# Macaron block: gated FFNs around gated delta-rule and state-space token mixing

A Trainium2 kernel in Tile, and a series of changes to it. Each change is traced through the code, then its result is given.

The kernel takes one sequence of 1024 tokens through a gated FFN, a mixer of eight gated delta-rule heads and sixteen state-space heads, a second FFN and a final norm. Large products split fp32 operands into `F32R` high and low parts, and three TensorE matmuls per operand pair accumulate in PSUM; many products also use a seven-product block scheme. While the first FFN runs, the generator `win_units` prepares seven weight units per chunk and stores them in the DRAM tiles `wu_scr`. Heads 0 to 3 project directly from `hhi` and `hlo`, and heads 4 to 7 read their units back through `unit_load`. Waits between engines and DMAs follow from the reads and writes of each tile, and a slot passes to the next tile of its tag when all accesses to the former tile are done.

## The inputs

The reference program's inputs, by name, type and shape:

~~~text
x: float32 [1, 1024, 1024]
ffn1_norm: float32 [1, 1024]
ffn1_w_gate: float32 [1, 1024, 2816]
ffn1_w_up: float32 [1, 1024, 2816]
ffn1_w_down: float32 [1, 2816, 1024]
mix_norm: float32 [1, 1024]
w_in: float32 [1, 1024, 6688]
gdn_conv_w: float32 [1, 4, 3072]
gdn_a_log: float32 [1, 8]
gdn_dt_bias: float32 [1, 8]
gdn_norm_w: float32 [1, 128]
ssm_conv_w: float32 [1, 4, 1536]
ssm_conv_b: float32 [1, 1536]
ssm_a_log: float32 [1, 16]
ssm_dt_bias: float32 [1, 16]
ssm_d: float32 [1, 16]
ssm_norm_w: float32 [1, 1024]
w_out: float32 [1, 2048, 1024]
ffn2_norm: float32 [1, 1024]
ffn2_w_gate: float32 [1, 1024, 2816]
ffn2_w_up: float32 [1, 1024, 2816]
ffn2_w_down: float32 [1, 2816, 1024]
final_norm: float32 [1024]
~~~

## The kernel

This version passes the check below. Parts that the changes do not touch are left out, as marked.

~~~python
from contextlib import ExitStack, nullcontext
import numpy as np
import concourse.bacc as bacc
import concourse.bass as bass
import concourse.tile as tile
from concourse import bass_utils, mybir
from concourse._compat import with_exitstack
from concourse.masks import make_identity
F32 = mybir.dt.float32
F32R = mybir.dt.float32r
I32 = mybir.dt.int32
BF16 = mybir.dt.bfloat16
AF = mybir.ActivationFunctionType
ALU = mybir.AluOpType
AX = mybir.AxisListType
PSUM = bass.MemoryType.PSUM
DRAM = bass.MemoryType.DRAM
P = 128
L = 1024
D = 1024
NB = L // P
NK = D // P
D_FF = 2816
NF2 = D_FF // 256
EPS = 1e-6
GH = 8
SH = 16
NG = GH + SH
DOWN_STEPS = [(i, min(2, NF2 - i)) for i in range(0, NF2, 2)]
COL_Q, COL_K, COL_V, COL_GZ = 0, 1024, 2048, 3072
COL_BA = 4096
COL_SZ = 4112
COL_XS = 5136
COL_B = 6160
COL_C = 6416
COL_DT = 6672
NEG = -1.0e30
# ... lines 38 to 44 left out
):
    nc = tc.nc
    V, A, G, T = nc.vector, nc.scalar, nc.gpsimd, nc.tensor
    ps = ctx.enter_context(tc.tile_pool(name="ps", bufs=1, space=PSUM))
    dram = ctx.enter_context(tc.tile_pool(name="dram", bufs=1, space=DRAM))
    const = ctx.enter_context(tc.tile_pool(name="const", bufs=1))
    wp = ctx.enter_context(tc.tile_pool(name="wp", bufs=2))
    ha = ctx.enter_context(tc.tile_pool(name="ha", bufs=1, reuse_waits="tile"))
    PS_BUFS = {"pj": 3, "mx": 2, "sc": 2, "oo": 1}
    def psum(tag):
        return ps.tile([P, 512], F32, name="ps_" + tag, tag=tag, bufs=PS_BUFS[tag])
    x_v = x[0].rearrange("(b p) d -> p b d", p=P)
    out_v = out[0].rearrange("(b p) d -> p b d", p=P)
    x_scr = dram.tile([P, NB, D], F32, name="x_scr")
    z_scr = [dram.tile([P, L], F32, name=f"z_scr{i}") for i in range(GH)]
    hid_scr = [{(m, i): dram.tile([P, c, 512], F32, name=f"hid_scr{n}_{m}_{i}")
                for m in range(1, 8) for i, c in DOWN_STEPS} for n in range(2)]
    g_scr = dram.tile([NG, L], F32, name="g_scr")
    wu_scr = [dram.tile([P, 7, 2, 512], F32, name=f"wu_scr{i}") for i in range(2 * (GH - 4))]
    t_scr = {m: dram.tile([P, 2, 4, 512], F32, name=f"t_scr{m}") for m in (4, 5, 6, 7)}
    mix_scr = [dram.tile([P, NB, 256], F32, name=f"mix_scr{i}") for i in range(4)]
    ssm_scr = [dram.tile([P, 2, L], F32, name=f"ssm_scr{i}") for i in range(4)]
    ident = const.tile([P, P], F32, name="ident")
    make_identity(nc, ident)
    triu = const.tile([P, P], F32, name="triu")
    G.memset(triu, 1.0)
    G.affine_select(out=triu, in_=triu, compare_op=ALU.is_ge, fill=0.0, base=0,
                    pattern=[[1, P]], channel_multiplier=-1)
    ones = const.tile([P, P], F32, name="ones")
    G.memset(ones, 1.0)
    cols = const.tile([P, 96 + 48 + 12 + 9 + 24], F32, name="cols")
# ... lines 76 to 80 left out
    def load_cols(pool):
        st = pool.tile([96, P], F32, name="colst", tag="q")
        st2 = pool.tile([93, P], F32, name="colst2", tag="q")
# ... lines 84 to 94 left out
    def rsqrt_into(pool, y, v, tag):
# ... lines 96 to 98 left out
        t = pool.tile([P, n], F32, name="rs_t", tag=tag)
# ... lines 100 to 103 left out
    def mm3(o, wh, wl, mh, ml, first, last):
        T.matmul(o, lhsT=wh, rhs=mh, start=first, stop=False)
        T.matmul(o, lhsT=wh, rhs=ml, start=False, stop=False)
        T.matmul(o, lhsT=wl, rhs=mh, start=False, stop=last)
    def wsplit(pool, st, tag):
        sh = list(st.shape)
        hi = pool.tile(sh, F32R, name="whi" + tag, tag="whi" + tag)
        lo = pool.tile(sh, F32R, name="wlo" + tag, tag="wlo" + tag)
        for j in range(2):
            if sh[1] < NK:
                n = sh[1] // 2
                sl = (slice(None), slice(j * n, (j + 1) * n))
            else:
                sl = (slice(None), slice(None), slice(j * P, (j + 1) * P))
            A.copy(out=hi[sl], in_=st[sl])
            V.tensor_tensor(out=lo[sl], in0=st[sl], in1=hi[sl].bitcast(F32), op=ALU.subtract)
        return hi, lo
    def load_cols_w(w, c0, c1=None):
        st = wp.tile([P, NK, 256], F32, name="wst", tag="wst")
# ... lines 123 to 129 left out
    def load_rows_w(pool, w, r0, tag):
        st = wp.tile([P, 2, D], F32, name="wst", tag="wst")
        nc.sync.dma_start(out=st, in_=w[r0:r0 + 256].rearrange("(c p) d -> p c d", p=P))
        return wsplit(pool, st, tag)
    def blocks(pool, name):
        t = [pool.tile([P, D], F32, name=name, tag=f"x{b}") for b in range(NB)]
        return t
    def rms_stats(pool, xt, b0, nb, junk):
        ss = pool.tile([P, nb], F32, name="ss")
        for i in range(nb):
            A.activation(out=junk, in_=xt[b0 + i], func=AF.Square, accum_out=ss[:, i:i + 1])
        v = pool.tile([P, nb], F32, name="ssv")
        V.tensor_scalar(out=v, in0=ss, scalar1=1.0 / D, scalar2=EPS, op0=ALU.mult, op1=ALU.add)
        r = pool.tile([P, nb], F32, name="rstd")
        rsqrt_into(pool, r, v, "rst")
        return r
    def normalise(half, pool, xt, tags=None, jtag=None):
        junk = (pool.tile([P, D], BF16, name="junk", tag="q") if jtag is None else
                ha.tile([P, D], BF16, name="junk", tag=jtag))
        r = rms_stats(pool, xt, half * 4, 4, junk)
        xns = []
        for i in range(4):
# ... lines 152 to 154 left out
            else:
                if i % 2 == 0:
                    xn2 = hbp[0].tile([P, 2, D], F32, name="xn", tag=tags[i // 2])
# ... lines 158 to 164 left out
    def normalise_pairs(pool, xt, jtag):
        junk = ha.tile([P, 2, D], BF16, name="junk2", tag=jtag)
        sums = [pool.tile([P, 2], F32, name="ss") for _ in range(2)]
# ... lines 168 to 172 left out
        for i in range(2):
            v = pool.tile([P, 2], F32, name="ssv")
            V.tensor_scalar(out=v, in0=sums[i], scalar1=1.0 / D, scalar2=EPS, op0=ALU.mult, op1=ALU.add)
            r = pool.tile([P, 2], F32, name="rstd")
# ... lines 177 to 182 left out
    def transposed(xns, k):
        pt = psum("sc")
        for i in range(4):
            T.transpose(pt[:, i * P:(i + 1) * P], xns[i][:, k * P:(k + 1) * P], ident)
        return pt
    hbp = []
    def new_ht():
        return ([ha.tile([P, 2, L], F32R, name="hhi", tag=f"h{i}") for i in range(4)],
                [ha.tile([P, 2, L], F32R, name="hlo", tag=f"h{i + 4}") for i in range(4)])
    def hsl(h, k, s):
        return h[k // 2][:, k % 2, s]
    def norm_ht(half, xns, wcol, hhi, hlo):
        ts = slice(half * 512, (half + 1) * 512)
        for k in range(NK):
# ... lines 197 to 201 left out
    def split2(hi, lo, src):
        return (A.copy(out=hi, in_=src),
                V.tensor_tensor(out=lo, in0=src, in1=hi.bitcast(F32), op=ALU.subtract))
    def split(hi, lo, src):
        return split2(hi, lo, src)[1]
    B_TAGS = {2: (ha, "h0", "h1"), 4: (ha, "h2", "h3"), 7: (ha, "h4", "h5"), 6: (ha, "h6", "h7"),
              3: (None, "b0", "b1"), 1: (None, "b2", "b3"), 5: (None, "b4", "b5")}
    def b_op(H, m):
        if m not in H:
            pool, th, tl = B_TAGS[m]
            pool = pool or hbp[0]
            H[m] = (pool.tile([P, 4, 512], F32R, name=f"bh{m}", tag=th),
                    pool.tile([P, 4, 512], F32R, name=f"bl{m}", tag=tl))
        return H[m]
    def b_first(pool, x0, wcol, H, r11):
        for k in range(4):
            A.mul(out=r11[:, k], in_=transposed(x0, k), mul=wcol[:, k:k + 1])
            split(b_op(H, 2)[0][:, k], b_op(H, 2)[1][:, k], r11[:, k])
            t = pool.tile([P, 512], F32, name="bs4", tag="q")
# ... lines 221 to 223 left out
    def b_second(pool, x0, x1, wcol, H, r11, r22, between):
        def operand(m, k, f):
            t = pool.tile([P, 512], F32, name="bs", tag="q")
            f(t)
            return split2(b_op(H, m)[0][:, k], b_op(H, m)[1][:, k], t)
        def scaled(pt, kx, other, op):
            return lambda t: V.scalar_tensor_tensor(out=t, in0=pt, scalar=wcol[:, kx:kx + 1], in1=other,
                                                    op0=ALU.mult, op1=op)
# ... lines 232 to 245 left out
    A_GROUPS = ((3, 2, 1, 5), (4, 7, 6))
    def a_load(w, p):
        raw = wp.tile([P, NK, 256], F32, name="wst", tag="wst")
        nc.sync.dma_start(out=raw, in_=w.rearrange("(k p) c -> p k c", p=P)[:, :, p * 256:(p + 1) * 256])
        return raw
    def a_ops(pool, *prods):
        hi = wp.tile([P, 4, 4, P], F32R, name="ah", tag="whi")
        lo = wp.tile([P, 4, 4, P], F32R, name="al", tag="wlo")
        for i, (raw, m, ops) in enumerate(prods):
            a11, a12 = raw[:, 0:4, 0:P], raw[:, 4:8, 0:P]
            a21, a22 = raw[:, 0:4, P:2 * P], raw[:, 4:8, P:2 * P]
            v = {3: a11, 4: a22, 2: (a21, a22, ALU.add), 1: (a11, a22, ALU.add), 5: (a11, a12, ALU.add),
                 7: (a12, a22, ALU.subtract), 6: (a21, a11, ALU.subtract)}[m]
            if isinstance(v, tuple):
                t = pool.tile([P, 4, P], F32, name="as", tag="q")
                V.tensor_tensor(out=t, in0=v[0], in1=v[1], op=v[2])
                v = t
            last = split2(hi[:, i], lo[:, i], v)
            ops[m] = hi[:, i], lo[:, i]
        return last
    A_START = (((0, 2), (0, 4), (1, 2), (1, 4)), ((0, 3), (1, 3), (0, 6), (1, 6)),
               ((0, 5), (1, 5), (0, 7), (1, 7)), ((0, 1), (1, 1)))
    def a_start(pool, raws, ops, n):
        a_ops(pool, *((raws[j], m, ops[j]) for j, m in A_START[n]))
    def prod(H, bank, ops, m, first):
        (wh, wl), (bh, bl) = ops[m], H[m]
        for k in range(4):
            a, z = first and k == 0, k == 3
            T.matmul(bank, lhsT=wh[:, k], rhs=bh[:, k], start=a, stop=False, skip_group_check=True)
            T.matmul(bank, lhsT=wh[:, k], rhs=bl[:, k], start=False, stop=False, skip_group_check=True)
            T.matmul(bank, lhsT=wl[:, k], rhs=bh[:, k], start=False, stop=z, skip_group_check=True)
    def open_bank(H, st, c, m, t, tag=None):
        bank = st[c] = psum(tag or {"c12": "pj", "c21": "mx", "c11": "pj", "c22": "oo"}[c])
        prod(H, bank, st, m, True)
        if t is not None:
            A.copy(out=t, in_=bank)
            st[f"m{m}"] = t
    def first_products(pool, H, ops):
        for st in ops:
            open_bank(H, st, "c21", 2, pool.tile([P, 512], F32, name="m2f"))
            prod(H, st["c21"], st, 4, False)
        for st in ops:
            open_bank(H, st, "c12", 3, pool.tile([P, 512], F32, name="m3", tag="q"))
    def gate_up_all(pool, H, w_gate, w_up, scr, raws, ops, last, work, tail, side):
        todo = [(p, w) for p in range(NF2) for w in (w_gate, w_up)]
        loads = todo[4:]
        def wtile(gate, name):
            return work.tile([P, 512], F32, name=name, tag="sg" if gate else "mu", bufs=8 if gate else 3)
        def next_load():
            raws.pop(0)
            if loads:
                pn, wn = loads.pop(0)
                raws.append(a_load(wn, pn))
# ... lines 299 to 306 left out
        def gated(o, bank, j):
            if j == 0:
                return A.activation(out=o, in_=bank, func=AF.Silu)
            return V.tensor_tensor(out=o, in0=bank, in1=o, op=ALU.mult)
# ... lines 311 to 345 left out
        for i, (p, w) in enumerate(todo):
# ... lines 347 to 350 left out
            if i + 1 < len(todo):
                nxt.append({})
            def prep(grp):
                for _ in range(2 if i % 8 == 7 else 1):
                    next(side, None)
                if nxt:
                    made = a_ops(pool, *((raws[0], m, nxt[0]) for m in A_GROUPS[grp]))
                    if i == 2 and grp == 0:
                        first_hid(made)
                elif tail:
                    tail.pop(0)()
                if raws and grp == 1:
                    next_load()
            def wt(name):
                return wtile(gate, name)
            open_bank(H, st, "c12", 3, pool.tile([P, 512], F32, name="m3", tag="q"))
# ... lines 367 to 397 left out
    HID_OPS = {1: (0, 3, ALU.add), 2: (2, 3, ALU.add), 3: (0,), 4: (3,), 5: (0, 1, ALU.add),
               6: (2, 0, ALU.subtract), 7: (1, 3, ALU.subtract)}
    W_OPS = {1: (0, 3, ALU.add), 2: (0,), 3: (1, 3, ALU.subtract), 4: (2, 0, ALU.subtract), 5: (3,),
             6: (0, 1, ALU.add), 7: (2, 3, ALU.add)}
    DOWN_ORDER = (3, 2, 5, 4, 1, 6, 7)
    BANKS_A, BANKS_B = ("pj", "pj", "pj", "oo"), ("sc", "sc", "mx", "mx")
    def hid_store(work, scr, p, *blk):
        for m in DOWN_ORDER:
            x, *y = HID_OPS[m]
            t = blk[x]
            if y:
                t = work.tile([P, 512], F32, name="hs", tag="hs", bufs=5)
# ... lines 410 to 412 left out
    class Down:
# ... lines 414 to 421 left out
        def block(self, m, blk, i, n, raw):
            first, tags = {0: (2, ("h3", "h4", "h5")), 3: (3, ("h0", "h1", "h2"))}.get(blk, (None, None))
            if first is None or m == 7:
                t = raw[:, 0:n]
            else:
                if m == first and i % 4 == 0:
                    self.keep[blk, i // 4] = ha.tile([P, 2, 2, 512], F32, name=f"keep{blk}", tag=tags[i // 4])
# ... lines 429 to 433 left out
        def prep(self):
            if self.cnt % 2:
                next(self.side, None)
            if not self.todo:
                return
            m, i, n = self.todo.pop(0)
            c, self.cnt = self.cnt, self.cnt + 1
            raw = wp.tile([P, 2, 2, 512], F32, name="wst", tag="wst")
            x, *y = W_OPS[m]
            src = self.block(m, x, i, n, raw[:, 0])
            other = self.block(m, y[0], i, n, raw[:, 1]) if y else None
            hraw = hbp[0].tile([P, 2, 512], F32, name="hraw", tag=f"b{3 + c % 3}")
            nc.sync.dma_start(out=hraw[:, 0:n], in_=self.scr[m, i])
            if y:
                V.tensor_tensor(out=raw[:, 0, 0:n], in0=src, in1=other, op=y[1])
                src = raw[:, 0, 0:n]
            w = wp.tile([P, 2, 2, 512], F32R, name="wd", tag=("whi", "wlo")[c % 2])
            th = "b3" if self.tail > 3 and not self.todo else f"b{c % 3}"
            h = hbp[0].tile([P, 2, 2, 512], F32R, name="hid", tag=th)
            split(h[:, 0, 0:n], h[:, 1, 0:n], hraw[:, 0:n])
            self.last = split(w[:, 0, 0:n], w[:, 1, 0:n], src)
            self.ready.append((h, w, n))
    def down_all(dtmp, xt, x_src, dn, before_last, first_done, early, done):
        def temps(name, pool, tags):
            ts = [pool.tile([P, 2, 512], F32, name=name, tag=tag) for tag in tags]
            return [ts[i // 2][:, i % 2] for i in range(4)]
        def product(bank, h, w, n, i, first, last):
            bs = slice(i * P, (i + 1) * P)
            for k in range(n):
# ... lines 463 to 467 left out
        def acc(o, bank, other=None, scale=0.5):
            V.scalar_tensor_tensor(out=o, in0=bank, scalar=scale, in1=o if other is None else other,
                                   op0=ALU.mult, op1=ALU.add)
        def half(ts):
            return [xt[4 - 4 * (ts // 2) + i][:, ts % 2 * 512:(ts % 2 + 1) * 512] for i in range(4)]
# ... lines 473 to 528 left out
    win = w_in[0]
    w_seq = []
    for un in range(4):
        if un % 2 == 0:
            w_seq.append((COL_B + un // 2 * P, COL_C + un // 2 * P))
        w_seq.append((COL_XS + un * 256, None))
        w_seq.append((COL_SZ + un * 256, None))
    for h in range(4):
        w_seq.append((COL_Q + h * P, COL_K + h * P))
        w_seq.append((COL_V + h * P, COL_GZ + h * P))
    w_ready = []
    def prefetch():
        if w_seq:
            w_ready.append(load_cols_w(win, *w_seq.pop(0)))
    def next_w():
        w = w_ready.pop(0)
        prefetch()
        return w
    NESTED, UP_CHUNKS = 4, 6
    IN_ORDER = (1, 6, 2, 7, 5, 3, 4)
    win_v = win.rearrange("(k p) c -> p k c", p=P)
    def win_units(raws, chunks):
        for c in chunks:
            raw = raws.tile([P, 2, NK, P], F32, name="wraw")
            for j, c0 in enumerate(((COL_Q, COL_K), (COL_V, COL_GZ))[c % 2]):
                nc.sync.dma_start(out=raw[:, j], in_=win_v[:, :, c0 + (c // 2 + NESTED) * P:c0 + (c // 2 + NESTED + 1) * P])
            a11, a12, a21, a22 = (raw[:, j, 4 * i:4 * i + 4].rearrange("p k c -> p (k c)")
                                  for j in range(2) for i in range(2))
            def unit(m, src):
                parts = [raws.part(dt) for dt in (F32R, F32R)]
                split(*parts, src)
                for i, t in enumerate(parts):
                    nc.sync.dma_start(out=wu_scr[c][:, IN_ORDER.index(m), i], in_=t.bitcast(F32))
            def summed(x, y, op):
                t = raws.tmp.tile([P, 512], F32, name="wsum", tag="m2f")
                V.tensor_tensor(out=t, in0=x, in1=y, op=op)
                return t
            yield
            unit(1, a11)
            yield
            unit(2, a12)
            yield
            unit(4, a22)
            s1 = summed(a21, a22, ALU.add)
            yield
            unit(5, s1)
            yield
            s2 = summed(s1, a11, ALU.subtract)
            unit(6, s2)
            yield
            unit(3, summed(a12, s2, ALU.subtract))
            yield
            unit(7, summed(a11, a21, ALU.subtract))
    class RawPool:
        def __init__(self, pool, tmp, parts):
            self.pool, self.tmp, self.parts = pool, tmp, parts
        def tile(self, shape, dt, name):
            return self.pool.tile(shape, dt, name=name)
        def part(self, dt):
            if self.parts:
                return self.pool.tile([P, 512], dt, name="wunit", bufs=4)
            return self.tmp.tile([P, 512], dt, name="wunit", tag="q")
    gates_w = []
    def load_gates_w():
        gw = wp.tile([P, NK, 64], F32R, name="gw", tag="wst")
        gates_w.append(gw)
        st = wp.tile([P, NK, 32], F32, name="gst", tag="wst")
# ... lines 596 to 600 left out
    def ffn_pools(c):
        hbp[:] = [c.enter_context(tc.tile_pool(name="hb", bufs=1, reuse_waits="tile"))]
        return c.enter_context(tc.tile_pool(name="np", bufs=1, reuse_waits="tile"))
    class NormPool:
        def __init__(self, pool):
            self.pool = pool
        def tile(self, shape, dt, name, tag=None, bufs=None):
            tag = tag or name
            return self.pool.tile(shape, dt, name=name, tag=tag, bufs=bufs or (4 if tag == "q" else 2))
    def start_rest(pool, H, w_gate, w_up, raws, ops):
        def f(n):
            if n == 0:
                first_products(pool, H, ops)
            a_start(pool, raws, ops, 2 + n)
            if n == 1:
                raws[:] = [a_load(w, 1) for w in (w_gate, w_up)]
        return f
    def gate_up_phase(n, npool, H, w_gate, w_up, w_down, raws, ops, last):
        dn = Down(w_down, hid_scr[n], (2, 4)[n])
        with tc.tile_pool(name=f"work{n}", bufs=1, side="right", reuse_waits="tile") as work:
            with tc.tile_pool(name=f"side{n}", bufs=1, reuse_waits="tile") as sp:
                side = win_units(RawPool(sp, npool, True), range(UP_CHUNKS)) if n == 0 else iter(())
                gate_up_all(npool, H, w_gate, w_up, hid_scr[n], raws, ops, last, work, [dn.prep, dn.prep], side)
        return dn
    with ExitStack() as c1:
        npool = NormPool(ffn_pools(c1))
        H = {}
        with tc.tile_pool(name="x1", bufs=1, side="right", reuse_waits="tile") as xp, \
                tc.tile_pool(name="keep", bufs=1, side="right", reuse_waits="tile") as kp:
# ... lines 630 to 640 left out
            r11, r22 = (kp.tile([P, 4, 512], F32, name=f"keepx{i}") for i in range(2))
# ... lines 642 to 648 left out
        xp = c1.enter_context(tc.tile_pool(name="x1b", bufs=1, side="right", reuse_waits="tile"))
        xt = blocks(xp, "xtb")
        h2 = []
        def norm_first():
            h2.extend(new_ht())
            for b in range(4):
                nc.sync.dma_start(out=x_scr[:, b], in_=xt[b])
            norm_ht(0, normalise(0, npool, xt), nrm[1], *h2)
        ss = const.tile([P, 8], F32, name="ss2")
        xns = []
        def square(i, dh):
            junk = npool.tile([P, 512], BF16, name="junk", tag="q")
            A.activation(out=junk, in_=xt[4 + i][:, dh * 512:(dh + 1) * 512], func=AF.Square,
                         accum_out=ss[:, 4 * dh + i:4 * dh + i + 1])
        def norm_second(i):
# ... lines 664 to 667 left out
            v = npool.tile([P, 2], F32, name="ssv")
            V.tensor_tensor(out=v, in0=ss[:, i - 1:i + 1], in1=ss[:, 3 + i:5 + i], op=ALU.add)
            V.tensor_scalar(out=v, in0=v, scalar1=1.0 / D, scalar2=EPS, op0=ALU.mult, op1=ALU.add)
            r = npool.tile([P, 2], F32, name="rstd")
            rsqrt_into(npool, r, v, "rst")
            xn = hbp[0].tile([P, 2, D], F32, name="xn", tag=("b3", "b0")[i // 2])
# ... lines 674 to 678 left out
        def before_last():
            load_gates_w()
            prefetch()
        with tc.tile_pool(name="dtmp0", bufs=1, reuse_waits="tile") as dtmp, \
                tc.tile_pool(name="side", bufs=1, reuse_waits="tile") as sp:
# ... lines 684 to 687 left out
    gp = cm.enter_context(tc.tile_pool(name="gates", bufs=1, reuse_waits="tile"))
    def proj_half(hi, lo, j, half):
        cs = slice(j * P, (j + 1) * P)
        ts = slice(half * 512, (half + 1) * 512)
        p = psum("pj")
        for k in range(NK):
            mm3(p, hi[:, k, cs], lo[:, k, cs], hsl(hhi, k, ts), hsl(hlo, k, ts), k == 0, k == NK - 1)
        return p
    def proj_z(zts):
        w = next_w()
        for j in range(2):
            for half in range(2):
                A.activation(out=zts[j][:, half * 512:(half + 1) * 512], in_=proj_half(*w, j, half),
                             func=AF.Silu)
    def conv_taps(pre, cw, c, dst):
        for t in range(3):
            V.scalar_tensor_tensor(out=dst, in0=pre[:, t:t + L], scalar=cw[:, t, c:c + 1], in1=dst,
                                   op0=ALU.mult, op1=ALU.add)
    def conv_silu(pool, w, j, cw, c, dst, bias=None, between=None):
        pre = gp.tile([P, 1028], F32, name="pre")
        G.memset(pre[:, 0:3], 0.0)
        for half in range(2):
            if between is not None:
                between(half)
            p = proj_half(*w, j, half)
            A.copy(out=pre[:, 3 + half * 512:3 + (half + 1) * 512], in_=p)
            A.mul(out=dst[:, half * 512:(half + 1) * 512], in_=p, mul=cw[:, 3, c:c + 1])
        conv_taps(pre, cw, c, dst)
        if bias is None:
            A.activation(out=dst, in_=dst, func=AF.Silu)
        else:
            A.activation(out=dst, in_=dst, func=AF.Silu, bias=bias)
    beta = gp.tile([P, NB, GH], F32, name="beta")
    dtn = gp.tile([P, NB, SH], F32, name="dtn")
    ngc = gp.tile([P, NB, NG], F32, name="ngc")
    egt = gp.tile([P, NB, NG], F32, name="egt")
    wend = gp.tile([P, NB, NG], F32, name="wend")
    negeg = gp.tile([P, NB, GH], F32, name="negeg")
    dxe = gp.tile([P, NB, SH], F32, name="dxe")
    d_bc = gp.tile([P, SH], F32, name="d_bc")
    nc.sync.dma_start(out=d_bc, in_=ssm_d[0].partition_broadcast(P))
    dcol = gp.tile([P, 8], F32, name="dcol")
# ... lines 730 to 734 left out
    s1 = cs_.enter_context(tc.tile_pool(name="ssm1", bufs=1, reuse_waits="tile"))
    s2p = cs_.enter_context(tc.tile_pool(name="ssm2", bufs=2, reuse_waits="tile"))
    with tc.tile_pool(name="gtmp", bufs=1, side="right", reuse_waits="tile") as tp:
        bias = tp.tile([P, NG], F32, name="gbias")
        nc.sync.dma_start(out=bias[:, 0:GH], in_=gdn_dt_bias[0].partition_broadcast(P))
        nc.sync.dma_start(out=bias[:, GH:NG], in_=ssm_dt_bias[0].partition_broadcast(P))
        alog = tp.tile([P, NG], F32, name="alog")
# ... lines 742 to 744 left out
        gsb = gp.tile([64, L], F32, name="gsb", tag="xst", bufs=2)
        def gate_proj(half):
            ts = slice(half * 512, (half + 1) * 512)
            p = psum("pj")
            for k in range(NK):
                T.matmul(p[0:64], lhsT=gw[:, k], rhs=hsl(hhi, k, ts), start=(k == 0), stop=False)
                T.matmul(p[0:64], lhsT=gw[:, k], rhs=hsl(hlo, k, ts), start=False, stop=(k == NK - 1))
            A.copy(out=gsb[:, ts], in_=p[0:64])
        with tc.issue_after(last_h.ins):
            wa = next_w()
        bt = gp.tile([P, L], F32, name="bt", tag="xst", bufs=2)
# ... lines 756 to 760 left out
        glo = tp.tile([P, NB, 32], F32, name="glo", tag="q")
        A.copy(out=glo, in_=ptv[:, :, 32:64])
        gt = tp.tile([P, NB, 32], F32, name="gt")
        V.tensor_tensor(out=gt, in0=ptv[:, :, 0:32], in1=glo, op=ALU.add)
        e1 = tp.tile([P, NB, GH], F32, name="e1")
# ... lines 766 to 768 left out
        av = tp.tile([P, NB, NG], F32, name="av")
        V.tensor_tensor(out=av, in0=gt[:, :, GH:32],
                        in1=bias.unsqueeze(1).to_broadcast([P, NB, NG]), op=ALU.add)
        sp = tp.tile([P, NB, NG], F32, name="sp")
        s = tp.tile([P, NB, NG], F32, name="s")
        s2 = tp.tile([P, NB, NG], F32, name="s2")
        q = tp.tile([P, NB, NG], F32, name="q")
# ... lines 776 to 789 left out
        g = tp.tile([P, NB, NG], F32, name="g", tag="s")
# ... lines 791 to 797 left out
        gc = tp.tile([P, NB, NG], F32, name="gc", tag="s2")
# ... lines 799 to 808 left out
        grow = s2p.tile([NG, L], F32, name="grow", tag="md", bufs=4)
        for half in range(2):
            pr = psum("mx")
            for i in range(4):
                T.transpose(pr[0:NG, i * P:(i + 1) * P], gc[:, half * 4 + i, :], ident)
            A.copy(out=grow[:, half * 512:(half + 1) * 512], in_=pr[0:NG])
        nc.sync.dma_start(out=g_scr, in_=grow)
    def causal(t, reps):
        G.affine_select(out=t, in_=t, compare_op=ALU.is_ge, fill=NEG, base=0,
                        pattern=[[0, r] for r in reps] + [[1, P]], channel_multiplier=-1)
    def token_sums(pool, sq, dst):
        p = psum("mx")
        for j in range(4):
            T.matmul(p[32 * j:32 * j + 32, 0:256], lhsT=ones[:, 0:32], rhs=sq[:, j * 256:(j + 1) * 256],
                     start=True, stop=True)
        row = pool.tile([P, 256], F32, name="row")
        A.copy(out=row, in_=p[:, 0:256])
        scr = dram.tile([4, 256], F32, name="row_scr", bufs=2)
        nc.sync.dma_start(out=scr, in_=row[0:P:32])
        nc.sync.dma_start(out=dst, in_=scr.rearrange("j (c p) -> p (j c)", p=P))
    def token_operands(k):
        b11, b12, b21, b22 = ([hsl(t, k + 4 * i, slice(j * 512, (j + 1) * 512)).bitcast(F32) for t in (hhi, hlo)]
                              for i in range(2) for j in range(2))
        def put(m, t):
            hi = tt.tile([P, 512], F32R, name="thi")
            lo = tt.tile([P, 512], F32R, name="tlo")
            split(hi, lo, t)
            for i, part in enumerate((hi, lo)):
                nc.sync.dma_start(out=t_scr[m][:, i, k], in_=part.bitcast(F32))
        def step(t, x, y, op):
            V.tensor_tensor(out=t, in0=x, in1=y, op=op)
        t = tt.tile([P, 512], F32, name="tsum")
# ... lines 841 to 854 left out
    tt = cs_.enter_context(tc.tile_pool(name="tokens", bufs=1, side="right", reuse_waits="tile"))
    rstd_g = []
    for un in range(4):
        grp = un // 2
        if un % 2 == 0:
            if grp > 0:
                wa = next_w()
                bt = gp.tile([P, L], F32, name="bt", tag="xst", bufs=2)
                conv_silu(s1, wa, 0, cw_s, 8 + grp, bt, bias=cb_s[:, 8 + grp:9 + grp])
            ct = s1.tile([P, L], F32, name="ct")
            conv_silu(s1, wa, 1, cw_s, 10 + grp, ct, bias=cb_s[:, 10 + grp:11 + grp])
            bn = s1.tile([P, NB, P], F32, name="bn")
            cbt = s1.tile([P, NB, P], F32, name="cbt")
# ... lines 868 to 881 left out
        for j in range(2):
            xs_t = (gp if j else s1).tile([P, L], F32, name="xs", tag="xst", bufs=2)
# ... lines 884 to 887 left out
        def bc2(t, b0):
            return t[:, b0:b0 + 2, hs4].unsqueeze(3).to_broadcast([P, 2, 4, 64])
        zts = [s2p.tile([P, L], F32, name="zt", tag=f"zt{j}") for j in range(2)]
# ... lines 891 to 893 left out
        for b0 in range(0, NB, 2):
# ... lines 895 to 900 left out
            for name, lst, sc in (("xdt", xdts, bc2(dtn, b0)), ("xe", xes, bc2(dxe, b0))):
                t = s1.tile([P, 2, 256], F32, name=name, tag=name, bufs=4)
# ... lines 903 to 906 left out
        def state():
# ... lines 908 to 910 left out
            sn = s2p.tile([P, 256], F32, name="sn2", bufs=5)
# ... lines 912 to 920 left out
        def decays(b):
            md = s2p.tile([P, 4, 2, P], F32, name="md", bufs=4)
            bs2 = slice(b * P, (b + 2) * P)
            nc.sync.dma_start(out=md, in_=g_scr[GH + 4 * un:GH + 4 * un + 4, bs2]
                              .rearrange("h (c t) -> h c t", c=2).partition_broadcast(P))
            cte = s2p.tile([P, 4, 2, P], F32, name="cte")
            A.activation(out=cte, in_=md, func=AF.Exp)
            V.tensor_tensor(out=cte, in0=cte, in1=ct[:, bs2].rearrange("p (c t) -> p c t", c=2)
                            .unsqueeze(1).to_broadcast([P, 4, 2, P]), op=ALU.mult)
            causal(md, (4, 2))
            for i in range(4):
                hh = GH + 4 * un + i
                for j in range(2):
                    A.activation(out=md[:, i, j], in_=md[:, i, j], func=AF.Exp,
                                 bias=ngc[:, b + j, hh:hh + 1])
            with tc.issue_after(last_x.ins):
                made = V.tensor_tensor(out=md, in0=md, in1=cbt[:, b:b + 2].unsqueeze(1)
                                       .to_broadcast([P, 4, 2, P]), op=ALU.mult)
            return md, cte, made
        for b0 in range(0, NB, 4):
# ... lines 941 to 951 left out
            def inter(n, c, *heads):
                b, py, _, cte, _ = pairs[n]
                if sts[b + c] is not None:
                    for i in heads:
                        m = head_mm(py, b + c, i, sts[b + c], cte)
                    return m
            first = inter(1, 1, 0)
            tc.add_manual_dep(first.ins, pairs[1][4].ins.name, mybir.DependencyInfo(
# ... lines 960 to 974 left out
        for j in range(2):
            V.tensor_tensor(out=zts[j], in0=xst[j], in1=zts[j], op=ALU.mult)
            nc.sync.dma_start(out=ssm_scr[un][:, j], in_=zts[j])
            if un % 2 == 0 and j == 0:
                sq = s1.tile([P, L], F32, name="sq")
# ... lines 980 to 983 left out
        if un % 2 == 1:
            sv = const.tile([P, NB], F32, name=f"sv{grp}")
            token_sums(s1, sq, sv)
            V.tensor_scalar(out=sv, in0=sv, scalar1=1.0 / 512.0, scalar2=EPS, op0=ALU.mult, op1=ALU.add)
            rg = const.tile([P, NB], F32, name=f"rg{grp}")
# ... lines 989 to 991 left out
    def out_load(grp):
        nat = natp.tile([P, NB, 256], F32, name="nat")
        nc.sync.dma_start(out=nat, in_=mix_scr[grp])
        zg = natp.tile([P, 2, L], F32, name="zg")
        for j in range(2):
            nc.sync.dma_start(out=zg[:, j], in_=z_scr[2 * grp + j])
        return nat, zg
    def out_prep(nat, zg, mh, ml):
        for j in range(2):
            for half in range(2):
                pt = psum("mx")
                for i in range(4):
                    T.transpose(pt[:, i * P:(i + 1) * P], nat[:, half * 4 + i, j * P:(j + 1) * P], ident)
                ts = slice(half * 512, (half + 1) * 512)
                m = zg[:, j, ts]
                V.scalar_tensor_tensor(out=m, in0=pt, scalar=nw[:, 0:1], in1=m,
                                       op0=ALU.mult, op1=ALU.mult)
                A.copy(out=mh[:, j, ts], in_=m)
                V.tensor_tensor(out=ml[:, j, ts], in0=m, in1=mh[:, j, ts].bitcast(F32), op=ALU.subtract)
    def ssm_prep(n, mh, ml):
        y = wp.tile([P, 2, L], F32, name="nat", tag="wst")
        nc.sync.dma_start(out=y, in_=ssm_scr[n])
        for j in range(2):
            wcol = nw[:, 1 + 2 * n + j:2 + 2 * n + j]
            A.mul(out=mh[:, j], in_=y[:, j], mul=wcol)
            V.scalar_tensor_tensor(out=ml[:, j], in0=y[:, j], scalar=wcol, in1=mh[:, j].bitcast(F32),
                                   op0=ALU.mult, op1=ALU.subtract)
    def group_prep(n):
        w = load_rows_w(wp, w_out[0], (4 + n) * 256, "")
        m = out_bufs[1][n % 2 * 2:n % 2 * 2 + 2]
        ssm_prep(n, *m)
        return w, m
    out_bufs, ready0 = [], []
    def out_start():
        out_bufs.append([ha.tile([P, 2, D], F32, name="xa", tag=f"h{i}") for i in range(4)])
        out_bufs.append([ha.tile([P, 2, L], F32R, name="mtt", tag=f"h{i + 4}") for i in range(4)])
        ready0.append(group_prep(0))
    units = []
    def unit_load(s):
        if s < 7 * len(wu_scr):
            c, i = divmod(s, 7)
            u = slots[s % 4]
            nc.sync.dma_start(out=u.bitcast(F32), in_=wu_scr[c][:, i])
            units.append((s, u))
    def unit_prod(bank, m, first):
# ... lines 1037 to 1044 left out
    def chunk(d0, d1):
# ... lines 1046 to 1059 left out
        V.tensor_tensor(out=d1[:, hi], in0=y, in1=d1[:, hi], op=ALU.add)
        unit_prod(z, 3, False)
        V.tensor_tensor(out=d0[:, hi], in0=z, in1=d0[:, hi], op=ALU.add)
        unit_prod(y, 4, False)
        A.copy(out=d1[:, lo], in_=y)
    def conv_from(pre, c, dst):
        A.mul(out=dst, in_=pre[:, 3:3 + L], mul=cw_g[:, 3, c:c + 1])
        conv_taps(pre, cw_g, c, dst)
        A.activation(out=dst, in_=dst, func=AF.Silu)
    def first_token_tiles():
        H_IN[7] = []
        for i, tag in enumerate(("nat", "zg")):
            t = natp.tile([P, 4, 512], F32R, name="t3", tag=tag)
            nc.sync.dma_start(out=t.bitcast(F32), in_=t_scr[7][:, i])
            H_IN[7].append([t[:, k] for k in range(4)])
    def token_tile(m):
        H_IN[m] = []
        for i, tag in enumerate(("whi", "wlo")):
            t = wp.tile([P, 4, 512], F32R, name=f"t{m}", tag=tag)
            nc.sync.dma_start(out=t.bitcast(F32), in_=t_scr[m][:, i])
            H_IN[m].append([t[:, k] for k in range(4)])
    def first_units():
        for i in range(2):
            t = wp.tile([P, 2, 2, 512], F32R, name="wunits", tag="wst")
            slots.extend(t[:, j] for j in range(2))
        for s in range(4):
            unit_load(s)
    def other_token_tiles():
        for m, k0, j in ((1, 0, 0), (2, 4, 0), (3, 4, 1), (4, 0, 1)):
            H_IN[m] = [[hsl(t, k0 + k, slice(j * 512, (j + 1) * 512)) for k in range(4)] for t in (hhi, hlo)]
        for i, t in enumerate((hhi, hlo)):
            for j in range(2):
                nc.sync.dma_start(out=t[j][:, :, 512:L].bitcast(F32), in_=t_scr[4][:, i, 2 * j:2 * j + 2])
        token_tile(5)
    slots, H_IN = [], {}
    cn = ExitStack()
    natp = cn.enter_context(tc.tile_pool(name="natp", bufs=1, side="right", reuse_waits="tile"))
    first_token_tiles()
    with ExitStack() as cg:
        g1 = cg.enter_context(tc.tile_pool(name="gdn1", bufs=1, reuse_waits="tile"))
        g2 = cg.enter_context(tc.tile_pool(name="gdn2", bufs=2, reuse_waits="tile"))
        for h in range(GH):
            hl = h % 2
            qt = gp.tile([P, L], F32, name="qt", tag="xst", bufs=2)
            kt = g2.tile([P, L], F32, name="kt", bufs=3)
            vt_ = g1.tile([P, L], F32, name="vt_")
            if h < NESTED:
                wa = next_w()
                conv_silu(g1, wa, 0, cw_g, h, qt)
                conv_silu(g1, wa, 1, cw_g, 8 + h, kt)
                wa = next_w()
                if h == NESTED - 1:
                    first_units()
                    token_tile(6)
                pre = gp.tile([P, 1028], F32, name="pre")
                G.memset(pre[:, 0:3], 0.0)
                zc = g1.tile([P, L], F32, name="zc", tag="zc")
                for half in (1, 0):
                    ts = slice(half * 512, (half + 1) * 512)
                    A.copy(out=pre[:, 3 + half * 512:3 + (half + 1) * 512], in_=proj_half(*wa, 0, half))
                    A.activation(out=zc[:, ts], in_=proj_half(*wa, 1, half), func=AF.Silu)
                conv_from(pre, 16 + h, vt_)
                if h == NESTED - 1:
                    other_token_tiles()
            else:
                pre = [gp.tile([P, 1028], F32, name="pre"), g1.tile([P, 1028], F32, name="pre2")]
                for t in pre:
                    G.memset(t[:, 0:3], 0.0)
                chunk(pre[0][:, 3:3 + L], pre[1][:, 3:3 + L])
                conv_from(pre[0], h, qt)
                conv_from(pre[1], 8 + h, kt)
                pre = gp.tile([P, 1028], F32, name="pre")
                G.memset(pre[:, 0:3], 0.0)
                zc = g1.tile([P, L], F32, name="zc", tag="zc")
                chunk(pre[:, 3:3 + L], zc)
# ... lines 1135 to 1139 left out
            qe = g2.tile([P, L], F32, name="qe")
            dt = g2.tile([P, NB, P], F32, name="dt")
# ... lines 1142 to 1147 left out
            u = g2.tile([P, NB, P], F32, name="u")
            tk = g2.tile([P, NB], F32, name="tk")
            br2 = g2.tile([P, NB], F32, name="br2")
            for b0 in range(0, NB, 2):
                pg = psum("mx")
                b2 = slice(b0, b0 + 2)
                for i in range(2):
# ... lines 1155 to 1158 left out
                    jd = g1.tile([P, P], BF16, name="jd")
# ... lines 1160 to 1172 left out
            fs_u = dram.tile([4, NB, 32, 32], F32, name="fs_u", bufs=2)
# ... lines 1174 to 1176 left out
            vr = g2.tile([P, NB, P], F32, name="vr")
            ssq = g2.tile([P, NB], F32, name="ssq")
            rin = g2.tile([P, NB], F32, name="rin")
            rsqrt_into(g2, rin, tk, "rst")
            V.tensor_tensor(out=rin, in0=rin, in1=tk, op=ALU.mult)
            qsq = g1.tile([P, L], F32, name="qsq", tag="zc")
            A.activation(out=qsq, in_=qt, func=AF.Square)
            token_sums(g1, qsq, ssq)
            cq = g2.tile([P, NB], F32, name="cq")
# ... lines 1186 to 1195 left out
            fs_x = dram.tile([4, NB, 32, 32], F32, name="fs_x", bufs=2)
            fu = g1.tile([P, 32, 32], F32, name="fu")
            for q in range(4):
                nc.sync.dma_start(out=fu[32 * q:32 * q + 32], in_=fs_u.rearrange("j b s l -> (j b) s l"))
            fx = g1.tile([P, 8, 32], F32, name="fx")
            ft = g1.tile([P, 80], F32, name="ft")
# ... lines 1202 to 1214 left out
            lv = g1.tile([P, 4, 256], F32, name="lv")
            xd, xtr, mt = (lv[:, i].rearrange("p (b l) -> p b l", b=NB) for i in range(3))
            lv2 = g1.tile([P, 2, NB, 64], F32, name="lv2", tag="fu")
# ... lines 1218 to 1254 left out
            kd = g1.tile([P, NB, P], F32, name="kd")
# ... lines 1256 to 1264 left out
            for b in range(NB):
                bs = slice(b * P, (b + 1) * P)
                rr = vr[:, b]
                if st is not None:
                    p1 = psum("sc")
                    T.matmul(p1[:, 0:P], lhsT=kt[:, bs], rhs=st, start=True, stop=True)
                    rr = g2.tile([P, P], F32, name="rr")
# ... lines 1272 to 1275 left out
                vn = g2.tile([P, P], F32, name="vn")
# ... lines 1277 to 1281 left out
                if b < NB - 1:
                    p3 = psum("sc")
                    T.matmul(p3[:, 0:P], lhsT=kd[:, b], rhs=vn, start=True, stop=True)
                    sn = g2.tile([P, P], F32, name="sn")
# ... lines 1286 to 1292 left out
            sso = g2.tile([P, NB], F32, name="sso")
            for b in range(NB):
                jk = g2.tile([P, P], BF16, name="jk2", bufs=1)
                A.activation(out=jk, in_=vr[:, b], func=AF.Square, accum_out=sso[:, b:b + 1])
            V.scalar_tensor_tensor(out=sso, in0=sso, scalar=1.0 / P, in1=cq, op0=ALU.mult, op1=ALU.add)
            co = g2.tile([P, NB], F32, name="co")
# ... lines 1299 to 1305 left out
    xp2 = c2.enter_context(tc.tile_pool(name="x2", bufs=1, side="right", reuse_waits="tile"))
    xt2 = blocks(xp2, "xt2")
    xa, mtt = out_bufs
    def out_w(pr, dh):
        st = wp.tile([P, 4, 512], F32, name="wst", tag="wst")
# ... lines 1311 to 1315 left out
        wh = pool.tile([P, 4, 512], F32R, name="whd", tag=th)
        wl = pool.tile([P, 4, 512], F32R, name="wld", tag=tl)
# ... lines 1318 to 1320 left out
        return wh, wl
    def group_tile(n, b, dh, w, m):
        bs = slice(b * P, (b + 1) * P)
        ds = slice(dh * 512, (dh + 1) * 512)
        p = psum("pj")
        for j in range(2):
            mm3(p, m[0][:, j, bs], m[1][:, j, bs], w[0][:, j, ds], w[1][:, j, ds], j == 0, j == 1)
        o = xa[b // 2][:, b % 2, ds]
        r = rstd_g[n // 2][:, b:b + 1]
        if n == 0:
            A.mul(out=o, in_=p, mul=r)
        else:
            V.scalar_tensor_tensor(out=o, in0=p, scalar=r, in1=o, op0=ALU.mult, op1=ALU.add)
    def pair_prep(n, g, ms, loaded=None):
        if n == 0:
            m = mtt[2 * g:2 * g + 2]
        else:
            m = [hbp[0].tile([P, 2, L], F32R, name="mt2", tag=f"b{2 * g + i}") for i in range(2)]
        out_prep(*(loaded or out_load(2 * n + g)), *m)
        ms.append(m)
    def pair_tile(b, dh, w, ms, o):
        bs = slice(b * P, (b + 1) * P)
        ds = slice(dh * 512, (dh + 1) * 512)
# ... lines 1344 to 1383 left out
    H = {}
    for b in range(NB):
# ... lines 1386 to 1388 left out
        if b == 5:
            x0 = normalise(0, npool, xt2, jtag="h6")
            r11, r22 = (natp.tile([P, 4, 512], F32, name="keepx", tag=t) for t in ("nat", "zg"))
# ... lines 1392 to 1397 left out
    xp2 = ctx.enter_context(tc.tile_pool(name="x2b", bufs=1, side="right", reuse_waits="tile"))
    xt2 = blocks(xp2, "xt2b")
    ss = const.tile([P, 8], F32, name="ss4")
    xw, rows = [], []
    def finish_first():
        wrow = ha.tile([P, D], F32, name="wrow", tag="h7")
        rows.append(wrow)
        xw.extend(ha.tile([P, 2, D], F32, name="xw", tag=f"h{i}") for i in range(2))
        nc.sync.dma_start(out=wrow, in_=final_norm.partition_broadcast(P))
        junk = npool.tile([P, D], BF16, name="junk", tag="q")
        r = rms_stats(npool, xt2, 0, 4, junk)
        rows.append(r)
    def part(i, dh):
        ds = slice(dh * 512, (dh + 1) * 512)
        junk = npool.tile([P, 512], BF16, name="junk", tag="q")
        A.activation(out=junk, in_=xt2[4 + i][:, ds], func=AF.Square, accum_out=ss[:, 4 * dh + i:4 * dh + i + 1])
        V.tensor_tensor(out=xw[i // 2][:, i % 2, ds], in0=xt2[4 + i][:, ds], in1=rows[0][:, ds], op=ALU.mult)
# ... lines 1415 to 1424 left out
    def finish(i):
        part(i, 0)
        v = npool.tile([P, 1], F32, name="ssv")
        V.scalar_tensor_tensor(out=v, in0=ss[:, i:i + 1], scalar=1.0 / D, in1=ss[:, 4 + i:5 + i],
                               op0=ALU.mult, op1=ALU.add)
        r = npool.tile([P, 1], F32, name="rstd")
# ... lines 1431 to 1436 left out
    with tc.tile_pool(name="dtmp1", bufs=1, reuse_waits="tile") as dtmp:
        down_all(dtmp, xt2, x_scr, dn, [between], finish_first, lambda i: None, finish)
NAMES = ["x", "ffn1_norm", "ffn1_w_gate", "ffn1_w_up", "ffn1_w_down", "mix_norm", "w_in",
# ... lines 1440 to 1442 left out
def kernel(**inputs):
# ... lines 1444 to 1447 left out
    for n in NAMES:
        a = arrays[n]
        t = nc.dram_tensor(f"in_{n}_dram", a.shape, mybir.dt.from_np(a.dtype), kind="ExternalInput")
        aps[n] = t.ap()
        feed[f"in_{n}_dram"] = a
    o = nc.dram_tensor("out_0_dram", arrays["x"].shape, F32, kind="ExternalOutput")
# ... lines 1454 to 1458 left out
~~~

## The check

Each version is built for the chip and then run in the instruction-level simulator with its race detector on. The run must end, and the outputs must be finite and agree with the reference within bounds. A version can fail by a data race (a PSUM bank conflict among them), a semaphore race, a deadlock, NaN or inf, wrong values, a read of memory that it has not written, or a refusal by the build. The simulator fills memory that was never written with NaN and refuses most reads of bytes that still belong to an earlier tile. Tile gives a tile its slot at its first write; tiles of one tag take their slots in the order in which the code first writes them, while other ready work may be reordered; a deadlock over slots is found when the kernel is built.

## Change 1, to the kernel above

~~~diff
--- before.py
+++ after.py
@@ -351,7 +351,7 @@
             if i + 1 < len(todo):
                 nxt.append({})
             def prep(grp):
-                for _ in range(2 if i % 8 == 7 else 1):
+                if grp or i % 4 == 2:
                     next(side, None)
                 if nxt:
                     made = a_ops(pool, *((raws[0], m, nxt[0]) for m in A_GROUPS[grp]))
~~~

The change alters how often `prep` inside `gate_up_all` advances `side`: once for group 1, and for group 0 only when `i % 4 == 2`. Two things are to be checked: whether the remaining `next(side, None)` calls carry `win_units` through all `UP_CHUNKS` chunks so that `wu_scr` is written before `unit_load` reads it, and whether no `wraw` or `wunit` tile is still needed when its `side` pool closes.

`win_units` has seven `yield` statements per chunk, the first of them after the `wraw` loads. A chunk's `unit(7, ...)` runs on the advance that also starts the next chunk, so six chunks need 6 × 7 + 1 = 43 advances. `todo` holds 22 steps, and `prep` makes each of the two `A_GROUPS` once for a step. Group 1 gives at most 22 advances and group 0 gives five, at i = 2, 6, 10, 14 and 18. Chunk 3 loads on advance 22, so 27 advances reach no further than `unit(6, s2)` of chunk 3.

When the pool `side0` closes, the suspended generator still names `raw`. `side` is local to `gate_up_phase`, which returns only `dn`, so the generator is not resumed and no released tile is read.

Unit 7 of chunk 3 belongs at `IN_ORDER.index(7)` = 3. Heads 4 to 7 call `chunk` twice each and need all eight tiles. `unit_load` with s = 24 has c = 3, i = 3 and copies that never-written place, full of NaN, into a weight slot, and the products would spread it.

Verdict: it produces NaN or inf.

Result: the version produced NaN or inf.

~~~text
NonfiniteError: wu_scr3_166 has 131072 nan elements, 100%
~~~

## Change 2, to the kernel above

~~~diff
--- before.py
+++ after.py
@@ -60,7 +60,7 @@
     hid_scr = [{(m, i): dram.tile([P, c, 512], F32, name=f"hid_scr{n}_{m}_{i}")
                 for m in range(1, 8) for i, c in DOWN_STEPS} for n in range(2)]
     g_scr = dram.tile([NG, L], F32, name="g_scr")
-    wu_scr = [dram.tile([P, 7, 2, 512], F32, name=f"wu_scr{i}") for i in range(2 * (GH - 4))]
+    wu_scr = [dram.tile([P, 7, 2, 512], F32, name=f"wu_scr{i}") for i in range(2 * (GH - 3))]
     t_scr = {m: dram.tile([P, 2, 4, 512], F32, name=f"t_scr{m}") for m in (4, 5, 6, 7)}
     mix_scr = [dram.tile([P, NB, 256], F32, name=f"mix_scr{i}") for i in range(4)]
     ssm_scr = [dram.tile([P, 2, L], F32, name=f"ssm_scr{i}") for i in range(4)]
@@ -104,7 +104,7 @@
     def mm3(o, wh, wl, mh, ml, first, last):
         T.matmul(o, lhsT=wh, rhs=mh, start=first, stop=False)
         T.matmul(o, lhsT=wh, rhs=ml, start=False, stop=False)
-        T.matmul(o, lhsT=wl, rhs=mh, start=False, stop=last)
+        return T.matmul(o, lhsT=wl, rhs=mh, start=False, stop=last)
     def wsplit(pool, st, tag):
         sh = list(st.shape)
         hi = pool.tile(sh, F32R, name="whi" + tag, tag="whi" + tag)
@@ -351,8 +351,6 @@
             if i + 1 < len(todo):
                 nxt.append({})
             def prep(grp):
-                for _ in range(2 if i % 8 == 7 else 1):
-                    next(side, None)
                 if nxt:
                     made = a_ops(pool, *((raws[0], m, nxt[0]) for m in A_GROUPS[grp]))
                     if i == 2 and grp == 0:
~~~

The change enlarges `wu_scr` from eight tiles to ten, makes `mm3` return its last matmul, and removes the `next(side, None)` loop from `prep` in `gate_up_all`. Two things are to be checked: whether `unit_load`, bounded by `7 * len(wu_scr)`, reads only chunks that have been written, and whether `win_units` for the first `UP_CHUNKS` chunks is still advanced to its end.

`unit_load` accepts s below `7 * len(wu_scr)`, which rises from 56 to 70. Heads 4 to 7 call `chunk` twice each and use eight chunks, so tiles 8 and 9 serve no head. The first reads come in `first_units`, at `h == NESTED - 1`: s = 0 to 3 give c = 0 and i = 0 to 3, all in `wu_scr[0]`. These reads need chunk 0 to be written and do not touch the raised part of the bound. The value that `mm3` now returns leaves its three matmuls as they were.

Chunks 0 to 5 belong to `win_units(..., range(UP_CHUNKS))`. Creating a generator executes none of its body. The body starts at the first advance, and six chunks of seven `yield` statements end at advance 43. The deleted loop in `prep` held those `next(side, None)` calls, so the pool `side0` closes on a generator that was never started: no `wraw` load, no split and no store to these six tiles.

`unit_load(0)` then copies never-written memory, which is NaN, into a half of `wunits`. Head 4 would multiply by it as a weight, and the result would not be finite.

Verdict: it produces NaN or inf.

Result: the version produced NaN or inf.

~~~text
NonfiniteError: wu_scr0_163 has 131072 nan elements, 100%
~~~

## Change 3, to the kernel above

~~~diff
--- before.py
+++ after.py
@@ -821,7 +821,7 @@
         for j in range(4):
             T.matmul(p[32 * j:32 * j + 32, 0:256], lhsT=ones[:, 0:32], rhs=sq[:, j * 256:(j + 1) * 256],
                      start=True, stop=True)
-        row = pool.tile([P, 256], F32, name="row")
+        row = pool.tile([P, 256], F32, name="row", tag="fx")
         A.copy(out=row, in_=p[:, 0:256])
         scr = dram.tile([4, 256], F32, name="row_scr", bufs=2)
         nc.sync.dma_start(out=scr, in_=row[0:P:32])
@@ -1012,16 +1012,32 @@
         y = wp.tile([P, 2, L], F32, name="nat", tag="wst")
         nc.sync.dma_start(out=y, in_=ssm_scr[n])
         for j in range(2):
-            wcol = nw[:, 1 + 2 * n + j:2 + 2 * n + j]
-            A.mul(out=mh[:, j], in_=y[:, j], mul=wcol)
-            V.scalar_tensor_tensor(out=ml[:, j], in0=y[:, j], scalar=wcol, in1=mh[:, j].bitcast(F32),
-                                   op0=ALU.mult, op1=ALU.subtract)
+            ssm_split(n, j, y, mh, ml)
+    def ssm_split(n, j, y, mh, ml):
+        wcol = nw[:, 1 + 2 * n + j:2 + 2 * n + j]
+        A.mul(out=mh[:, j], in_=y[:, j], mul=wcol)
+        V.scalar_tensor_tensor(out=ml[:, j], in0=y[:, j], scalar=wcol, in1=mh[:, j].bitcast(F32),
+                               op0=ALU.mult, op1=ALU.subtract)
     def group_prep(n):
         w = load_rows_w(wp, w_out[0], (4 + n) * 256, "")
         m = out_bufs[1][n % 2 * 2:n % 2 * 2 + 2]
         ssm_prep(n, *m)
         return w, m
-    out_bufs, ready0 = [], []
+    def group_tile(n, b, dh, w, m):
+        bs = slice(b * P, (b + 1) * P)
+        ds = slice(dh * 512, (dh + 1) * 512)
+        p = psum("pj")
+        for j in range(2):
+            last = mm3(p, m[0][:, j, bs], m[1][:, j, bs], w[0][:, j, ds], w[1][:, j, ds], j == 0, j == 1)
+        o = out_bufs[0][b // 2][:, b % 2, ds]
+        r = rstd_g[n // 2][:, b:b + 1]
+        if n == 0:
+            moved.append(A.mul(out=o, in_=p, mul=r))
+        else:
+            V.scalar_tensor_tensor(out=o, in0=p, scalar=r, in1=o, op0=ALU.mult, op1=ALU.add)
+        return last
+    FIRST_TILES = 4
+    out_bufs, ready0, moved = [], [], []
     def out_start():
         out_bufs.append([ha.tile([P, 2, D], F32, name="xa", tag=f"h{i}") for i in range(4)])
         out_bufs.append([ha.tile([P, 2, L], F32R, name="mtt", tag=f"h{i + 4}") for i in range(4)])
~~~

The change gives `row` in `token_sums` the tag `fx`, factors `ssm_split` out of `ssm_prep`, and adds an earlier `group_tile` with `FIRST_TILES` and `moved`. Two things are to be checked: whether every call of `group_tile` reaches a definition whose names and `mm3` result serve it, and whether `row` and `fx` in `gdn1` can take turns in one slot without a lost value or a deadlock.

`group_tile` is bound twice in one function, by the added `def` and by the one after `out_w`. In the kernel above only the second exists, and a call made before it would find no binding. Every call therefore runs after it and uses its body, which ignores what `mm3` returns. The added body, whose `last` would be None, is replaced before use. `ssm_split` is bound above the line that creates `out_bufs`, hence before `out_start` can reach `group_prep(0)`, and it issues the same `A.mul` and subtraction for j = 0 and 1.

`row` takes 256 × 4 = 1024 bytes per partition and `fx` takes 8 × 32 × 4 = 1024, in one slot of `gdn1`. The call `token_sums(s1, sq, sv)` meets no other printed tile with the tag `fx` in `ssm1`. `token_sums` writes `row`, and its only reader is the store to `scr`, which needs nothing of `fx`. `fx` is made further down in the head, so it waits for that store to finish, and the sums are by then in DRAM. The next head's `row` waits for accesses to `fx` in the head before. Each tile waits only for earlier code, so no circle closes and no value is lost.

Verdict: it passes the check.

Result: the version passed the check.
